# A change to a kernel

A Trainium2 kernel in Tile. Each change is traced through the code before it is run; then its result is given, and at the end why.

## The inputs

From the reference program:

~~~python
D_MODEL = 1024
BATCH = 1
SEQ = 512
DEPTH = 2
DA_HEADS = 4
DA_QK_DIM = 64
DA_V_DIM = 2 * DA_QK_DIM
DA_WIDTH = DA_HEADS * DA_V_DIM
Q_BLOCK = 128
HG_HEADS = 4
HG_K = 128
HG_V = 128
HG_KW = HG_HEADS * HG_K
HG_WIDTH = HG_HEADS * HG_V
HG_CHUNK = 64
SG_GROUPS = 8
SG_CHUNK = 128
SG_WIDTH = D_MODEL
SG_GROUP_DIM = SG_WIDTH // SG_GROUPS
REL_BUCKETS = 32
REL_MAX_DIST = 128
D_FF = -(-8 * D_MODEL // (3 * 256)) * 256
N_EVEN = (DEPTH + 1) // 2
N_ODD = DEPTH // 2
EVEN_SPLITS = (DA_WIDTH, DA_WIDTH, DA_WIDTH, HG_KW, HG_KW, HG_KW, HG_WIDTH, HG_WIDTH)
EVEN_IN = sum(EVEN_SPLITS)
ODD_IN = 2 * SG_WIDTH
EPS = 1e-6
kernel_name = 'hybrid_diffattn_hgrn2_sgu_encoder'
_drawn_inputs = setup_inputs
def setup_inputs(seed: int = 0) -> dict:
    key = jax.random.key(seed)
    ks = jax.random.split(key, 22)
    def nrm(k, shape, scale):
        return jax.random.normal(k, shape, jnp.float32) * scale
    return {
        'x': nrm(ks[0], (BATCH, SEQ, D_MODEL), 1.0),
        'rel_bias': nrm(ks[1], (REL_BUCKETS, DA_HEADS), 0.5),
        'norm_mix': 1.0 + nrm(ks[2], (DEPTH, D_MODEL), 0.02),
        'norm_ffn': 1.0 + nrm(ks[3], (DEPTH, D_MODEL), 0.02),
        'norm_final': 1.0 + nrm(ks[4], (D_MODEL,), 0.02),
        'w_in_even': nrm(ks[5], (N_EVEN, D_MODEL, EVEN_IN), D_MODEL ** -0.5),
        'w_out_even': nrm(ks[6], (N_EVEN, DA_WIDTH + HG_WIDTH, D_MODEL), (DA_WIDTH + HG_WIDTH) ** -0.5),
        'lambda_q1': nrm(ks[7], (N_EVEN, DA_QK_DIM), 0.1),
        'lambda_k1': nrm(ks[8], (N_EVEN, DA_QK_DIM), 0.1),
        'lambda_q2': nrm(ks[9], (N_EVEN, DA_QK_DIM), 0.1),
        'lambda_k2': nrm(ks[10], (N_EVEN, DA_QK_DIM), 0.1),
        'da_subln': 1.0 + nrm(ks[11], (N_EVEN, DA_V_DIM), 0.02),
        'hg_lb_fwd': nrm(ks[12], (N_EVEN, HG_KW), 0.1),
        'hg_lb_bwd': nrm(ks[13], (N_EVEN, HG_KW), 0.1),
        'hg_norm': 1.0 + nrm(ks[14], (N_EVEN, HG_V), 0.02),
        'w_in_odd': nrm(ks[15], (N_ODD, D_MODEL, ODD_IN), D_MODEL ** -0.5),
        'sg_norm': 1.0 + nrm(ks[16], (N_ODD, SG_WIDTH), 0.02),
        'sg_w': nrm(ks[17], (N_ODD, SG_GROUPS, SG_CHUNK, SG_CHUNK), SG_CHUNK ** -0.5),
        'sg_b': 1.0 + nrm(ks[18], (N_ODD, SG_GROUPS, SG_CHUNK), 0.1),
        'w_out_odd': nrm(ks[19], (N_ODD, SG_WIDTH, D_MODEL), SG_WIDTH ** -0.5),
        'w_ffn_in': nrm(ks[20], (DEPTH, D_MODEL, 2 * D_FF), D_MODEL ** -0.5),
        'w_ffn_out': nrm(ks[21], (DEPTH, D_FF, D_MODEL), D_FF ** -0.5),
    }
def setup_inputs(seed=0):
    import zlib
    import numpy as np
    out = dict(_drawn_inputs(seed))
    spreads = {}
    factors = {'norm_ffn': 3.325,
     'norm_final': 23.544,
     'lambda_q2': 6.661,
     'lambda_k2': 8.0,
     'da_subln': 4.415,
     'hg_norm': 6.483,
     'sg_norm': 106.75,
     'lambda_q1': 64.0,
     'lambda_k1': 64.0,
     'sg_b': 21.487}
    for name, (base, spread) in spreads.items():
        noise = np.random.default_rng([zlib.crc32(name.encode()), seed]).standard_normal(out[name].shape)
        drawn = base * np.exp(spread * noise) if base else spread * noise
        out[name] = __import__('jax').numpy.asarray(drawn.astype(out[name].dtype))
    for name, factor in factors.items():
        out[name] = (out[name] * factor).astype(out[name].dtype)
    return out
~~~

## The kernel

This version passes the check below. Lines that stand in the diff are not repeated here, as marked.

~~~python
# ... lines 1 to 3 stand in the diff
from concourse import mybir
from concourse.masks import make_identity
from concourse._compat import with_exitstack
F32 = mybir.dt.float32
F32R = mybir.dt.float32r
U8 = mybir.dt.uint8
AF = mybir.ActivationFunctionType
ALU = mybir.AluOpType
P = 128
S = 512
D = 1024
KC = D // P
NF = 2816 // P
# ... lines 17 to 23 stand in the diff
    tc: tile.TileContext,
    xT: bass.AP,
    we: bass.AP,
    wev: bass.AP,
    woe: bass.AP,
    wo: bass.AP,
    wov: bass.AP,
    woo: bass.AP,
    wfi: bass.AP,
    wfo: bass.AP,
    cols: bass.AP,
    lams: bass.AP,
    rel_bias: bass.AP,
    sgn: bass.AP,
    sgw: bass.AP,
    sgb: bass.AP,
    onehot: bass.AP,
    masks: bass.AP,
    out: bass.AP,
):
# ... lines 44 to 51 stand in the diff
    aux = ctx.enter_context(tc.tile_pool(name="aux", bufs=4, space=bass.MemoryType.PSUM))
# ... lines 53 to 58 stand in the diff
        return sp.tile(list(shape), dt, name=name)
    def pacc(name):
        return acc.tile([P, S], F32, tag="acc", name=name)
    def paux(name):
        return aux.tile([P, S], F32, tag="aux", name=name)
    def f32(ap):
# ... lines 65 to 72 stand in the diff
    plan += [wev[0, i] for i in range(4)]
# ... lines 74 to 92 stand in the diff
        src = plan[i]
        n = src.shape[-1]
        state["next"] += 1
        raw = wp.tile([P, D], F32, tag="raw", name=f"raw{i}")
        nc.sync.dma_start(raw[:, :n], src)
        hi = wp.tile([P, D], F32R, tag="whi", name=f"whi{i}")
        lo = wp.tile([P, D], F32R, tag="wlo", name=f"wlo{i}")
        A.copy(hi[:, :n], raw[:, :n])
        V.tensor_tensor(lo[:, :n], raw[:, :n], f32(hi)[:, :n], ALU.subtract)
        ready.append((hi, lo))
# ... lines 103 to 151 stand in the diff
                dg[:, i].rearrange("p (b c) -> p b c", b=NB),
                ident.rearrange("p (b c) -> p b c", b=1).broadcast_to([P, NB, P]),
# ... lines 154 to 167 stand in the diff
            xp = big(f"x_{self.name}{k}", F32R)
            A.activation(xp[:, 0], h, AF.Copy, scale=g)
            V.scalar_tensor_tensor(out=xp[:, 1], in0=h, scalar=g, in1=f32(xp)[:, 0],
                                   op0=ALU.mult, op1=ALU.subtract)
            self.xs.append(xp)
            self.square(h)
# ... lines 174 to 189 stand in the diff
    make_identity(nc, ident)
    ones = cst.tile([P, 1], F32, name="ones")
    G.memset(ones, 1.0)
    mhalf = cst.tile([P, NB], F32, name="mhalf")
# ... lines 194 to 208 stand in the diff
    G.tensor_copy(maskt, maskf)
    lb = cst.tile([P, 8], F32, name="lb")
    om = cst.tile([P, 8], F32, name="om")
    lraw = colt[:, 42:50]
    le = small("le", (P, 8))
    V.tensor_tensor(le, lraw, lraw, ALU.subtract)
    A.activation(le, le, AF.Exp)
    lr = small("lr", (P, 8))
    V.reciprocal(lr, le)
    V.tensor_tensor(le, le, lr, ALU.mult)
    V.tensor_tensor(lb, le, le, ALU.subtract)
    V.tensor_scalar(om, lb, -1.0, 1.0, ALU.mult, ALU.add)
    lt = tmp("lt", shape=(P, 256))
    nc.sync.dma_start(lt, lams.partition_broadcast(P))
    lprod = tmp("lprod", shape=(P, 128))
    lsum = small("lsum", (P, 2))
    for i in range(2):
        V.tensor_tensor_reduce(lprod[:, i * 64:i * 64 + 64], lt[:, i * 128:i * 128 + 64],
                               lt[:, i * 128 + 64:i * 128 + 128], 1.0, 0.0, ALU.mult, ALU.add,
                               lsum[:, i:i + 1])
    lexp = small("lexp", (P, 2))
    A.activation(lexp, lsum, AF.Exp)
    nlam = cst.tile([P, 1], F32, name="nlam")
    V.tensor_tensor(nlam, lexp[:, 1:2], lexp[:, 0:1], ALU.subtract)
    V.tensor_scalar(nlam, nlam, -0.2, 0.0, ALU.add, ALU.add)
# ... lines 234 to 407 stand in the diff
            mn = small("mn", (P, 2))
# ... lines 409 to 422 stand in the diff
            G.tensor_scalar(es[0], es[0], rs[:, 0:1], 0.0, ALU.mult, ALU.add)
            pr = tmp(f"pr{i}_{h}")
# ... lines 425 to 549 stand in the diff
        d = len(fin)
        n4.square(h)
        c = colt[:, 4 * KC + d:4 * KC + d + 1]
# ... lines 553 to 559 stand in the diff
        nc.sync.dma_start(out[d], fin[d])
def kernel(**inputs):
    import numpy as np
    import concourse.bacc as bacc
    from concourse.bass_utils import run_bass_kernel_spmd
    g = {k: np.asarray(v) for k, v in inputs.items()}
    def tiles(w):
        k, c = w.shape
        return np.ascontiguousarray(
            w.reshape(k // P, P, c // P, P).transpose(2, 1, 0, 3).reshape(c // P, P, k))
    def rows(w):
        return w.reshape(4, 2, P, S).transpose(0, 2, 1, 3).reshape(4, P, 2 * S)
    def col(v):
        return v.reshape(-1, P).T
    wie = g["w_in_even"][0]
    wio = g["w_in_odd"][0]
    cols = np.concatenate(
        [col(g["norm_mix"][0]), col(g["norm_ffn"][0]), col(g["norm_mix"][1]), col(g["norm_ffn"][1]),
         col(g["norm_final"]), col(g["da_subln"][0]), col(g["hg_norm"][0]), col(g["hg_lb_fwd"][0]),
         col(g["hg_lb_bwd"][0])], axis=1)
    lams = np.concatenate([g["lambda_q1"][0], g["lambda_k1"][0], g["lambda_q2"][0], g["lambda_k2"][0]])
    rel = np.arange(D) - (S - 1)
    n = np.abs(rel)
    edges = np.array([12, 16, 23, 32, 46, 64, 91])
# ... lines 584 to 590 stand in the diff
        "we": tiles(wie),
        "wev": np.stack([rows(wie[:, 1024:1536]), rows(wie[:, 3072:3584])]),
        "woe": tiles(g["w_out_even"][0]),
        "wo": tiles(wio[:, :D]),
        "wov": np.stack([rows(wio[:, D:D + S]), rows(wio[:, D + S:])]),
        "woo": tiles(g["w_out_odd"][0]),
        "wfi": np.stack([tiles(w) for w in g["w_ffn_in"]]),
        "wfo": np.stack([tiles(w) for w in g["w_ffn_out"]]),
        "cols": cols,
        "lams": lams,
        "rel_bias": g["rel_bias"],
        "sgn": g["sg_norm"][0],
        "sgw": g["sg_w"][0].transpose(2, 0, 1).reshape(P, D),
        "sgb": g["sg_b"][0].reshape(D),
        "onehot": onehot,
        "masks": masks,
    }
    arrays = {k: np.ascontiguousarray(v) for k, v in arrays.items()}
    nc = bacc.Bacc("TRN2", target_bir_lowering=False, num_devices=1)
    args = [nc.dram_tensor(k, v.shape, mybir.dt.from_np(v.dtype), kind="ExternalInput").ap()
            for k, v in arrays.items()]
    args.append(nc.dram_tensor("outT", (KC, P, S), F32, kind="ExternalOutput").ap())
    with tile.TileContext(nc) as tc:
        encoder_kernel(tc, *args)
    r = run_bass_kernel_spmd(nc, [arrays], core_ids=[0])
    o = r.results[0]["outT"]
    return np.ascontiguousarray(o.reshape(D, S).T).reshape(1, S, D)
~~~

## The check

Each version is built for the chip and then run in the instruction-level simulator with its race detector on. The run must end, and the outputs must be finite and agree with the reference within bounds. A version can fail by a data race, a semaphore race, a deadlock, NaN or inf, wrong values, a read of memory that it has not written, or a refusal by the build. The simulator fills memory that was never written with NaN and refuses most reads of bytes that still belong to an earlier tile. Tile gives a tile its slot at its first write; tiles of one tag take their slots in the order in which the code first writes them, while other ready work may be reordered; a deadlock over slots is found when the kernel is built. The race detector takes semaphore waits and drains, with what follows from them, as order. Queue order serves between TensorE's matmuls and transposes, except in the row-tile case below; on another engine it does not order a compute instruction's write after an earlier compute instruction's read, whatever the distance. It also counts as data races, when nothing orders them, two engines on one PSUM bank and 32-partition quadrant, reads included; two matmuls from different row tiles of one tiling mode into one bank and quadrant; and two Pool instructions in which different Q7 cores both read or both write the same 16 partitions, the cores being counted from each operand's start partition. A wait on an engine's compute instruction covers its earlier compute instructions. Most reads of SBUF or PSUM bytes last written under another tensor's name are refused, padding included.

## Change 1, to the kernel above

~~~diff
--- before.py
+++ after.py
@@ -1,3 +1,4 @@
+from collections import deque
 from contextlib import ExitStack
 import concourse.bass as bass
 import concourse.tile as tile
@@ -17,7 +18,48 @@
 NB = S // P
 EPS = 1e-6
 LOOKAHEAD = 3
-LEVELS = (1, 2, 4, 8, 16, 32, 64, 128, 256)
+N8 = 8
+LEVELS = (1, 2, 4, 8, 16, 32, 64)
+class Flow:
+    def __init__(self):
+        self.t = 0.0
+        self.fill = deque()
+        self.tasks = []
+        self.after = deque()
+    def spend(self, us):
+        self.t += us
+    def task(self, gen, wait=0.0):
+        self.tasks.append([self.t + wait, gen])
+    def when(self, cond, fn):
+        self.after.append((cond, fn))
+        self.settle()
+    def settle(self):
+        while self.after and self.after[0][0]():
+            self.after.popleft()[1]()
+    def advance(self, entry):
+        try:
+            w = next(entry[1])
+            entry[0] = self.t + w
+        except StopIteration:
+            self.tasks.remove(entry)
+        self.settle()
+    def run(self):
+        blocked = None
+        while self.fill or self.tasks:
+            due = [e for e in self.tasks if e[0] <= self.t]
+            if due:
+                self.advance(due[0])
+                continue
+            if self.fill and (blocked is None or blocked()):
+                try:
+                    blocked = next(self.fill[0])
+                except StopIteration:
+                    self.fill.popleft()
+                    blocked = None
+                continue
+            assert self.tasks
+            self.t = min(e[0] for e in self.tasks)
+        assert not self.after
 @with_exitstack
 def encoder_kernel(
     ctx: ExitStack,
@@ -44,8 +86,9 @@
     nc = tc.nc
     cst = ctx.enter_context(tc.tile_pool(name="cst", bufs=1))
     wp = ctx.enter_context(tc.tile_pool(name="wp", bufs=3))
-    bp = ctx.enter_context(tc.tile_pool(name="bp", bufs=34))
-    tp = ctx.enter_context(tc.tile_pool(name="tp", bufs=12))
+    bp = ctx.enter_context(tc.tile_pool(name="bp", bufs=18))
+    hp = ctx.enter_context(tc.tile_pool(name="hp", bufs=N8))
+    tp = ctx.enter_context(tc.tile_pool(name="tp", bufs=11))
     sp = ctx.enter_context(tc.tile_pool(name="sp", bufs=6))
     dp = ctx.enter_context(tc.tile_pool(name="dp", bufs=1, space=bass.MemoryType.DRAM))
     acc = ctx.enter_context(tc.tile_pool(name="acc", bufs=4, space=bass.MemoryType.PSUM))
@@ -53,6 +96,8 @@
     V, A, G, T = nc.vector, nc.scalar, nc.gpsimd, nc.tensor
     def big(name, dt=F32, shape=(P, 2, S)):
         return bp.tile(list(shape), dt, tag="big", name=name)
+    def huge(name, dt):
+        return hp.tile([P, 4, S], dt, tag="huge", name=name)
     def tmp(name, dt=F32, shape=(P, S)):
         return tp.tile(list(shape), dt, tag="tmp", name=name)
     def small(name, shape, dt=F32):
@@ -65,8 +110,17 @@
         return ap.bitcast(F32)
     def blk(ap, b):
         return ap[:, b * P:(b + 1) * P]
-    plan = []
-    plan += [we[m] for m in (12, 16, 20, 13, 17, 21)]
+    flow = Flow()
+    def mm(ps, lhsT, rhs, start, stop):
+        n = 1
+        for d in rhs.shape[1:]:
+            n *= d
+        if rhs.dtype == F32R:
+            flow.spend(0.216 * n / S)
+        else:
+            flow.spend(max(0.1, 0.218 * n / P))
+        T.matmul(ps, lhsT=lhsT, rhs=rhs, start=start, stop=stop)
+    plan = [we[m] for m in (12, 16, 20, 13, 17, 21)]
     plan += [wev[1, i] for i in range(4)]
     plan += [we[m] for m in (14, 18, 22, 15, 19, 23)]
     plan += [we[m] for m in (0, 4, 1, 5)]
@@ -74,19 +128,20 @@
     plan += [we[m] for m in (2, 6, 3, 7)]
     plan += [we[m] for m in (28, 29, 30, 31)]
     plan += [woe[m] for m in range(KC)]
+    pieces = ((0, 8), (8, 16), (16, NF))
     def ffn_plan(l):
         r = []
         for m in range(NF):
             r += [wfi[l, m], wfi[l, NF + m]]
         for d in range(KC):
-            r += [wfo[l, d, :, k0 * P:k1 * P] for k0, k1 in ((0, 8), (8, 16), (16, NF))]
+            r += [wfo[l, d, :, k0 * P:k1 * P] for k0, k1 in pieces]
         return r
     plan += ffn_plan(0)
     plan += [wov[h, i] for h in range(2) for i in range(4)]
     plan += [wo[m] for m in range(KC)]
     plan += [woo[m] for m in range(KC)]
     plan += ffn_plan(1)
-    ready = []
+    ready = deque()
     state = {"next": 0}
     def emit_weight():
         i = state["next"]
@@ -103,49 +158,59 @@
     def weight():
         while len(ready) <= LOOKAHEAD and state["next"] < len(plan):
             emit_weight()
-        return ready.pop(0)
-    def mm3(ps, wt, k, xp, start, stop):
+        return ready.popleft()
+    def steps(ps, wt, k, xp, start, stop):
         hi, lo = wt
-        T.matmul(ps, lhsT=blk(hi, k), rhs=xp[:, 0], start=start, stop=False)
-        T.matmul(ps, lhsT=blk(hi, k), rhs=xp[:, 1], start=False, stop=False)
-        T.matmul(ps, lhsT=blk(lo, k), rhs=xp[:, 0], start=False, stop=stop)
-    def project(xs, name):
+        mm(ps, blk(hi, k), xp[:, 0], start, False)
+        yield
+        mm(ps, blk(hi, k), xp[:, 1], False, False)
+        yield
+        mm(ps, blk(lo, k), xp[:, 0], False, stop)
+        yield
+    def always():
+        return True
+    def project(norm, name, done, cond=always):
         wt = weight()
         ps = pacc(name)
         for k in range(KC):
-            mm3(ps, wt, k, xs[k], k == 0, k == KC - 1)
-        return ps
-    def project_natural(xs, name):
+            while len(norm.xs) <= k:
+                yield lambda: len(norm.xs) > k
+            yield from steps(ps, wt, k, norm.xs[k], k == 0, k == KC - 1)
+        flow.when(cond, lambda: done(ps))
+    def project_natural(norm, name, done, cond=always):
         ps = [pacc(f"{name}{t}") for t in range(NB)]
         for i in range(4):
             hi, lo = weight()
             for j in range(2):
                 k = 2 * i + j
+                while len(norm.xs) <= k:
+                    yield lambda: len(norm.xs) > k
                 wh = hi[:, j * S:(j + 1) * S]
                 wl = lo[:, j * S:(j + 1) * S]
                 for t in range(NB):
-                    xh, xl = blk(xs[k][:, 0], t), blk(xs[k][:, 1], t)
-                    T.matmul(ps[t], lhsT=xh, rhs=wh, start=k == 0, stop=False)
-                    T.matmul(ps[t], lhsT=xh, rhs=wl, start=False, stop=False)
-                    T.matmul(ps[t], lhsT=xl, rhs=wh, start=False, stop=k == KC - 1)
-        return ps
+                    xh, xl = blk(norm.xs[k][:, 0], t), blk(norm.xs[k][:, 1], t)
+                    mm(ps[t], xh, wh, k == 0, False)
+                    yield
+                    mm(ps[t], xh, wl, False, False)
+                    yield
+                    mm(ps[t], xl, wh, False, k == KC - 1)
+                    yield
+        flow.when(cond, lambda: done(ps))
     def split(pair, src):
         A.copy(pair[:, 0], src)
         V.tensor_tensor(pair[:, 1], src, f32(pair)[:, 0], ALU.subtract)
-    def rstat(sq, n, name):
+    def rstat(sqs, n, name):
         ps = paux(f"st_{name}")
         for t in range(NB):
-            T.matmul(ps[:, t:t + 1], lhsT=blk(sq, t), rhs=ones, start=True, stop=True)
+            for i, sq in enumerate(sqs):
+                mm(ps[:, t:t + 1], blk(sq, t), ones, i == 0, i == len(sqs) - 1)
         ms = small("ms", (P, NB))
         V.tensor_scalar(ms, ps[:, 0:NB], 1.0 / n, EPS, ALU.mult, ALU.add)
         r = small("rr", (P, NB))
         G.tensor_tensor(r, ms, mhalf, ALU.pow)
-        return r
-    def spread(r, name):
         rp = small("rp", (P, 2, NB), F32R)
         V.tensor_copy(rp[:, 0], r)
         V.tensor_tensor(rp[:, 1], r, f32(rp)[:, 0], ALU.subtract)
-        ps = paux(f"sp_{name}")
         dg = big(f"dg_{name}", F32R)
         for i in range(2):
             V.tensor_tensor(
@@ -154,14 +219,22 @@
                 f32(rp)[:, i].rearrange("p (b c) -> p b c", c=1).broadcast_to([P, NB, P]),
                 ALU.mult,
             )
-            T.matmul(ps, lhsT=onesr, rhs=dg[:, i], start=i == 0, stop=i == 1)
+        return r, dg
+    def spread(dg, name):
+        ps = paux(f"sp_{name}")
+        for i in range(2):
+            mm(ps, onesr, dg[:, i], i == 0, i == 1)
         return ps
+    rp = ctx.enter_context(tc.tile_pool(name="rp", bufs=2))
     class Norm:
         def __init__(self, gain, name):
             self.gain = gain
             self.name = name
             self.xs = []
             self.sq = None
+            self.n = 0
+            self.R = None
+            self.col = None
         def add(self, h):
             k = len(self.xs)
             g = colt[:, self.gain * KC + k:self.gain * KC + k + 1]
@@ -174,16 +247,21 @@
         def square(self, h):
             sq = tmp(f"sq_{self.name}")
             A.square(sq, h)
+            self.n += 1
             if self.sq is None:
                 self.sq = sq
+            elif self.n < KC:
+                G.tensor_tensor(self.sq, self.sq, sq, ALU.add)
             else:
-                G.tensor_tensor(self.sq, self.sq, sq, ALU.add)
-        def finish(self):
-            self.col = rstat(self.sq, D, self.name)
-            ps = spread(self.col, self.name)
+                flow.task(self.finish(sq), 2.5)
+        def finish(self, sq):
+            self.col, dg = rstat([self.sq, sq], D, self.name)
+            yield 4.0
+            ps = spread(dg, self.name)
             self.R = rp.tile([P, S], F32, tag="R", name=f"R_{self.name}")
             A.copy(self.R, ps)
-    rp = ctx.enter_context(tc.tile_pool(name="rp", bufs=2))
+        def ok(self):
+            return self.R is not None
     colt = cst.tile([P, 50], F32, name="colt")
     nc.sync.dma_start(colt, cols)
     ident = cst.tile([P, P], F32, name="ident")
@@ -194,15 +272,14 @@
     G.memset(mhalf, -0.5)
     onesr = cst.tile([P, P], F32R, name="onesr")
     V.tensor_copy(onesr, ones.broadcast_to([P, P]))
-    norm = Norm(0, "m0")
-    xin = []
+    n0 = Norm(0, "m0")
     for j in range(KC // 2):
         xt = big(f"xin{j}")
         nc.sync.dma_start(xt, xT[j])
         if j == 0:
             emit_weight()
         for i in range(2):
-            norm.add(xt[:, i])
+            n0.add(xt[:, i])
     maskt = cst.tile([P, 7, P], U8, name="maskt")
     maskf = big("maskf", shape=(P, 7, P))
     nc.sync.dma_start(maskf, masks)
@@ -234,174 +311,181 @@
     subln = cst.tile([P, 1], F32, name="subln")
     V.tensor_scalar(subln, colt[:, 40:41], 0.8, 0.0, ALU.mult, ALU.add)
     hgn = colt[:, 41:42]
-    oht = big("oht", shape=(P, D))
-    nc.sync.dma_start(oht[0:32], onehot)
-    rbt = small("rbt", (32, 4))
-    nc.sync.dma_start(rbt, rel_bias)
-    ut = big("ut", shape=(P, D))
-    for i in range(2):
-        ps = paux(f"u{i}")
-        T.matmul(ps[0:4], lhsT=rbt, rhs=oht[0:32, i * S:(i + 1) * S], start=True, stop=True)
-        V.tensor_copy(ut[0:4, i * S:(i + 1) * S], ps[0:4])
-    ud = dp.tile([4, D], F32, name="ud")
-    nc.sync.dma_start(ud, ut[0:4])
     um = dp.tile([4, P, D], F32, name="um")
-    nc.sync.dma_start(um, bass.AP(ud.tensor, ud.offset, [[D, 4], [0, P], [1, D]]))
-    norm.finish()
-    xs, R = norm.xs, norm.R
-    def gla_scores(h):
-        raws = []
-        for n in ("q", "zf", "zb"):
-            ps = project(xs, f"{n}{h}")
-            t = tmp(f"{n}r{h}")
-            V.tensor_tensor(t, ps, R, ALU.mult)
-            raws.append(t)
+    def bias_table():
+        oht = big("oht", shape=(P, D))
+        nc.sync.dma_start(oht[0:32], onehot)
+        rbt = small("rbt", (32, 4))
+        nc.sync.dma_start(rbt, rel_bias)
+        ut = big("ut", shape=(P, D))
+        yield 5.0
+        for i in range(2):
+            ps = paux(f"u{i}")
+            mm(ps[0:4], rbt, oht[0:32, i * S:(i + 1) * S], True, True)
+            V.tensor_copy(ut[0:4, i * S:(i + 1) * S], ps[0:4])
+        ud = dp.tile([4, D], F32, name="ud")
+        nc.sync.dma_start(ud, ut[0:4])
+        nc.sync.dma_start(um, bass.AP(ud.tensor, ud.offset, [[D, 4], [0, P], [1, D]]))
+    flow.task(bias_table(), 20.0)
+    done = set()
+    def gla(h, raws):
+        while h >= 2 and ("gla", h - 2) not in done:
+            yield 1.0
         qr, zf, zb = raws
-        W1, W2, T1 = big(f"W1_{h}"), big(f"W2_{h}"), big(f"T1_{h}")
+        W, TT = huge(f"W_{h}", F32), huge(f"T_{h}", F32)
         for i, z in ((0, zf), (1, zb)):
             c = 4 * i + h
-            A.activation(T1[:, i], z, AF.Sigmoid)
-            kk = W2 if i == 0 else W1
-            A.activation(kk[:, 1], z, AF.Sigmoid, scale=-1.0)
-            G.tensor_scalar(T1[:, i], T1[:, i], om[:, c:c + 1], lb[:, c:c + 1], ALU.mult, ALU.add)
-            G.tensor_scalar(kk[:, 1], kk[:, 1], om[:, c:c + 1], 0.0, ALU.mult, ALU.add)
+            kk = W[:, 1] if i == 0 else W[:, 3]
+            A.activation(TT[:, i], z, AF.Sigmoid)
+            A.activation(kk, z, AF.Sigmoid, scale=-1.0)
+            G.tensor_scalar(TT[:, i], TT[:, i], om[:, c:c + 1], lb[:, c:c + 1], ALU.mult, ALU.add)
+            G.tensor_scalar(kk, kk, om[:, c:c + 1], 0.0, ALU.mult, ALU.add)
         q = tmp(f"qs{h}")
         A.activation(q, qr, AF.Sigmoid)
         V.tensor_tensor(q, q, qr, ALU.mult)
-        V.tensor_tensor(W1[:, 0], q, T1[:, 0], ALU.mult)
-        V.tensor_tensor(W2[:, 0], q, T1[:, 1], ALU.mult)
+        V.tensor_tensor(W[:, 2], q, TT[:, 0], ALU.mult)
+        V.tensor_tensor(W[:, 0], q, TT[:, 1], ALU.mult)
         kfb = tmp(f"kfb{h}")
-        G.tensor_tensor(kfb, W2[:, 1], W1[:, 1], ALU.add)
+        G.tensor_tensor(kfb, W[:, 1], W[:, 3], ALU.add)
+        yield 8.0
         ps = paux(f"id{h}")
         for b in range(NB):
-            T.matmul(blk(ps, b), lhsT=blk(kfb, b), rhs=blk(q, b), start=True, stop=True)
+            mm(blk(ps, b), blk(kfb, b), blk(q, b), True, True)
         att = tmp(f"att{h}")
         A.copy(att, ps)
-        TT = big(f"TT_{h}", shape=(P, D))
-        cur, base, n = T1, 0, S
-        off = 0
-        keep = {}
-        for li, s in enumerate(LEVELS):
-            KQ = big(f"KQ{s}_{h}")
-            def half(w, i, s=s):
-                return w.rearrange("p a (n two s) -> p a n two s", two=2, s=s)[:, :, :, i, :]
-            A.copy(half(KQ, 0), half(W2, 0))
-            A.copy(half(KQ, 1), half(W1, 1))
-            if s <= 64:
+        part = list(W.ap[0])
+        w0 = W.offset
+        t0, n = TT.offset, S
+        nxt = 2 * S
+        def mixed(i, c, n, s):
+            off = w0 + i * S + c
+            return bass.AP(W.tensor, off, [part, [2 * s, n // (2 * s)], [s + 2 * S, 2], [1, s]])
+        def half(i, e, s):
+            return W[:, i:i + 2].rearrange("p a (n two s) -> p a n two s", two=2, s=s)[:, :, :, e, :]
+        for li, s in enumerate(LEVELS + (128,)):
+            if s < P:
+                km = tmp(f"km{s}_{h}")
+                A.copy(km.rearrange("p (n two s) -> p n two s", two=2, s=s), mixed(1, 0, S, s))
+                if s == 1:
+                    yield 1.0
                 ps = paux(f"lv{s}_{h}")
                 for b in range(NB):
-                    T.matmul(blk(ps, b), lhsT=blk(KQ[:, 1], b), rhs=blk(KQ[:, 0], b),
-                             start=True, stop=True)
+                    mm(blk(ps, b), blk(km, b), mixed(0, b * P, P, s), True, True)
                 V.copy_predicated(
                     att.rearrange("p (b c) -> p b c", b=NB),
                     maskt[:, li:li + 1].broadcast_to([P, NB, P]),
                     ps.rearrange("p (b c) -> p b c", b=NB),
                 )
             else:
-                keep[s] = KQ
-            if s == 256:
-                break
-            c0 = cur[:, 0] if cur is T1 else cur[:, base:base + n]
-            step = S if cur is T1 else n
-            part = list(c0.ap[0])
-            te = bass.AP(c0.tensor, c0.offset, [part, [step, 2], [2, n // 2], [0, s]])
-            to = bass.AP(c0.tensor, c0.offset + 1 + step, [part, [-step, 2], [2, n // 2], [0, s]])
-            V.tensor_tensor(half(W1, 1), half(W1, 1), te, ALU.mult)
-            V.tensor_tensor(half(W2, 0), half(W2, 0), to, ALU.mult)
-            if s < 128:
-                nt = TT[:, off:off + n].rearrange("p (a m) -> p a m", a=2)
-                t0 = bass.AP(c0.tensor, c0.offset, [part, [step, 2], [2, n // 2]])
-                t1 = bass.AP(c0.tensor, c0.offset + 1, [part, [step, 2], [2, n // 2]])
-                G.tensor_tensor(nt, t0, t1, ALU.mult)
-                cur, base, n, off = TT, off, n // 2, off + n
-        pairs = []
-        for b in range(NB):
-            ps = paux(f"off{b}_{h}")
-            p1 = b ^ 1
-            oh = 1 - b // 2
-            T.matmul(blk(ps, p1), lhsT=blk(keep[128][:, 1], b), rhs=blk(keep[128][:, 0], p1),
-                     start=True, stop=True)
-            T.matmul(ps[:, oh * 256:oh * 256 + 256], lhsT=blk(keep[256][:, 1], b),
-                     rhs=keep[256][:, 0, oh * 256:oh * 256 + 256], start=True, stop=True)
-            ap = big(f"ap{b}_{h}", F32R)
-            pieces = [(att, b * P, b * P + P)]
-            if b > 0:
-                pieces.append((ps, 0, b * P))
-            if b < NB - 1:
-                pieces.append((ps, b * P + P, S))
-            for src, c0, c1 in pieces:
-                A.copy(ap[:, 0, c0:c1], src[:, c0:c1])
-                V.tensor_tensor(ap[:, 1, c0:c1], src[:, c0:c1], f32(ap)[:, 0, c0:c1], ALU.subtract)
-            pairs.append(ap)
-        return pairs
-    def values(name):
-        ps = project_natural(xs, name)
-        vs = []
-        for t in range(NB):
-            vr = tmp(f"{name}r{t}")
-            A.activation(vr, ps[t], AF.Copy, scale=norm.col[:, t:t + 1])
-            vp = big(f"{name}p{t}", F32R)
-            split(vp, vr)
-            vs.append(vp)
-        return vs
-    def weigh(vs, pairs, h, name):
+                p1 = paux(f"pa_{h}")
+                for b in range(NB):
+                    mm(blk(p1, b), blk(W[:, 3 if b % 2 else 1], b),
+                       blk(W[:, 0 if b % 2 else 2], b ^ 1), True, True)
+                hi = huge(f"ah_{h}", F32R)
+                lo = huge(f"al_{h}", F32R)
+                def diag(x):
+                    return bass.AP(x.tensor, x.offset, [part, [5 * P, NB], [1, P]])
+                def near(x):
+                    return bass.AP(x.tensor, x.offset + P, [part, [10 * P, 2], [3 * P, 2], [1, P]])
+                def put(view, src):
+                    A.copy(view(hi), src)
+                    V.tensor_tensor(view(lo), src, view(f32(hi)), ALU.subtract)
+                put(near, p1.rearrange("p (a b c) -> p a b c", a=2, b=2))
+                put(diag, att.rearrange("p (b c) -> p b c", b=NB))
+            te = bass.AP(TT.tensor, t0, [part, [n, 2], [2, n // 2], [0, s]])
+            to = bass.AP(TT.tensor, t0 + 1 + n, [part, [-n, 2], [2, n // 2], [0, s]])
+            V.tensor_tensor(half(2, 1, s), half(2, 1, s), te, ALU.mult)
+            V.tensor_tensor(half(0, 0, s), half(0, 0, s), to, ALU.mult)
+            if s < P:
+                m = n // 2
+                nt = bass.AP(TT.tensor, TT.offset + nxt, [part, [m, 2], [1, m]])
+                a0 = bass.AP(TT.tensor, t0, [part, [n, 2], [2, m]])
+                a1 = bass.AP(TT.tensor, t0 + 1, [part, [n, 2], [2, m]])
+                G.tensor_tensor(nt, a0, a1, ALU.mult)
+                t0, n, nxt = TT.offset + nxt, m, nxt + 2 * m
+            yield 3.0
+        for e in range(2):
+            p2 = paux(f"pf{e}_{h}")
+            for j in range(2):
+                b = 2 * e + j
+                oh = (1 - e) * 256
+                mm(p2[:, j * 256:j * 256 + 256], blk(W[:, 3 if e else 1], b),
+                   W[:, 0 if e else 2, oh:oh + 256], True, True)
+            def far(x, e=e, oh=oh):
+                return x[:, 2 * e:2 * e + 2, oh:oh + 256]
+            put(far, p2.rearrange("p (a c) -> p a c", a=2))
+        yield 4.0
+        while "vi" not in done:
+            yield 1.0
+        yield from weigh(vals["vi"], hi, lo, h, "b", gla_out)
+        done.add(("gla", h))
+    vals = {}
+    def values(name, norm):
+        def fin(ps):
+            hi, lo = huge(f"{name}h", F32R), huge(f"{name}l", F32R)
+            for t in range(NB):
+                c = norm.col[:, t:t + 1]
+                A.activation(hi[:, t], ps[t], AF.Copy, scale=c)
+                V.scalar_tensor_tensor(out=lo[:, t], in0=ps[t], scalar=c, in1=f32(hi)[:, t],
+                                       op0=ALU.mult, op1=ALU.subtract)
+            vals[name] = (hi, lo)
+            done.add(name)
+        return fin
+    def weigh(vs, hi, lo, h, name, fin):
+        vh, vl = vs
         ps = paux(f"o_{name}{h}")
         for b in range(NB):
-            vh, vl = blk(vs[b][:, 0], h), blk(vs[b][:, 1], h)
-            T.matmul(ps, lhsT=vh, rhs=pairs[b][:, 0], start=b == 0, stop=False)
-            T.matmul(ps, lhsT=vh, rhs=pairs[b][:, 1], start=False, stop=False)
-            T.matmul(ps, lhsT=vl, rhs=pairs[b][:, 0], start=False, stop=b == NB - 1)
+            mm(ps, blk(vh[:, b], h), hi[:, b], b == 0, False)
+            mm(ps, blk(vh[:, b], h), lo[:, b], False, False)
+            mm(ps, blk(vl[:, b], h), hi[:, b], False, b == NB - 1)
         o = tmp(f"or_{name}{h}")
-        A.copy(o, ps)
         sq = tmp(f"os_{name}{h}")
         A.square(sq, ps)
-        r = rstat(sq, P, f"{name}{h}")
-        return o, spread(r, f"{name}{h}")
-    onorm = []
-    opair = []
-    def gla_out(vs, pairs, h):
-        o, ps = weigh(vs, pairs, h, "b")
-        if h % 2 == 0:
-            opair.append(big(f"on{h}"))
-        on = opair[-1][:, h % 2]
+        A.copy(o, ps)
+        yield 2.0
+        _, dg = rstat([sq], P, f"{name}{h}")
+        yield 4.0
+        ps = spread(dg, f"{name}{h}")
+        fin(h, o, ps)
+    ons = {}
+    def gla_out(h, o, ps):
+        if h - h % 2 not in ons:
+            ons[h - h % 2] = big(f"on{h}")
+        on = ons[h - h % 2][:, h % 2]
         V.scalar_tensor_tensor(out=on, in0=o, scalar=hgn, in1=ps, op0=ALU.mult, op1=ALU.mult)
-        onorm.append(on)
-    pend = gla_scores(0)
-    p1 = gla_scores(1)
-    vi = values("vi")
-    gla_out(vi, pend, 0)
-    pend = p1
-    p2 = gla_scores(2)
-    gla_out(vi, pend, 1)
-    p3 = gla_scores(3)
-    gla_out(vi, p2, 2)
-    gla_out(vi, p3, 3)
-    def da_probs(h):
+    mix = {}
+    oas = {}
+    def da_out(h, o, ps):
+        V.scalar_tensor_tensor(out=o, in0=o, scalar=subln, in1=ps, op0=ALU.mult, op1=ALU.mult)
+        if h - h % 2 not in oas:
+            oas[h - h % 2] = huge(f"oa{h}", F32R)
+        pr = oas[h - h % 2][:, 2 * (h % 2):2 * (h % 2) + 2]
+        split(pr, o)
+        mix[h] = pr
+    def da(h, q, k):
+        while h >= 2 and ("da", h - 2) not in done:
+            yield 1.0
         bt = big(f"bt{h}", shape=(P, 896))
         rows = um[h]
         nc.sync.dma_start(bt, bass.AP(rows.tensor, rows.offset + P - 1, [[D - 1, P], [1, 896]]))
-        ps = project(xs, f"dq{h}")
-        q = tmp(f"dq_{h}")
-        V.scalar_tensor_tensor(out=q, in0=ps, scalar=0.125, in1=R, op0=ALU.mult, op1=ALU.mult)
-        Q = big(f"Q_{h}", F32R)
+        QK = huge(f"QK_{h}", F32R)
+        Q, Kh = QK[:, 0:2], QK[:, 2:4]
+        Qf, Kf = f32(QK)[:, 0:2], f32(QK)[:, 2:4]
+        Kl = big(f"Kl_{h}", F32R)
         lo, hi = slice(0, 64), slice(64, 128)
         A.copy(Q[lo, 0], q[lo])
         A.copy(Q[hi, 1], q[hi])
-        V.tensor_tensor(Q[hi, 0], q[lo], f32(Q)[lo, 0], ALU.subtract)
-        V.tensor_tensor(Q[lo, 1], q[hi], f32(Q)[hi, 1], ALU.subtract)
-        ps = project(xs, f"dk{h}")
-        k = tmp(f"dk_{h}")
-        V.tensor_tensor(k, ps, R, ALU.mult)
-        Kh = big(f"Kh_{h}", F32R)
-        Kl = big(f"Kl_{h}", F32R)
+        V.tensor_tensor(Q[hi, 0], q[lo], Qf[lo, 0], ALU.subtract)
+        V.tensor_tensor(Q[lo, 1], q[hi], Qf[hi, 1], ALU.subtract)
         G.memset(f32(Kl)[hi, 0], 0.0)
         G.memset(f32(Kl)[lo, 1], 0.0)
         A.copy(Kh[lo, 0], k[lo])
         A.copy(Kh[hi, 0], k[lo])
         A.copy(Kh[hi, 1], k[hi])
         A.copy(Kh[lo, 1], k[hi])
-        V.tensor_tensor(Kl[lo, 0], k[lo], f32(Kh)[lo, 0], ALU.subtract)
-        V.tensor_tensor(Kl[hi, 1], k[hi], f32(Kh)[hi, 1], ALU.subtract)
+        V.tensor_tensor(Kl[lo, 0], k[lo], Kf[lo, 0], ALU.subtract)
+        V.tensor_tensor(Kl[hi, 1], k[hi], Kf[hi, 1], ALU.subtract)
+        yield 6.0
         probs = []
         for i in range(NB):
             es = []
@@ -409,14 +493,15 @@
             sm = small("sm", (P, 2))
             for m in range(2):
                 ps = paux(f"s{m}_{i}_{h}")
-                T.matmul(ps, lhsT=blk(Q[:, m], i), rhs=Kh[:, m], start=True, stop=False)
-                T.matmul(ps, lhsT=blk(Q[:, m], i), rhs=Kl[:, m], start=False, stop=True)
+                mm(ps, blk(Q[:, m], i), Kh[:, m], True, False)
+                mm(ps, blk(Q[:, m], i), Kl[:, m], False, True)
                 e = tmp(f"e{m}_{i}_{h}")
                 b0 = 384 - i * P
                 V.tensor_tensor_reduce(e, ps, bt[:, b0:b0 + S], -1.0, 0.0, ALU.add, ALU.min,
                                        mn[:, m:m + 1])
                 A.activation(e, e, AF.Exp, bias=mn[:, m:m + 1], scale=-1.0, accum_out=sm[:, m:m + 1])
                 es.append(e)
+                yield 1.0
             rs = small("rs", (P, 2))
             V.reciprocal(rs, sm)
             V.tensor_tensor(rs[:, 1:2], rs[:, 1:2], nlam, ALU.mult)
@@ -425,125 +510,209 @@
             V.scalar_tensor_tensor(out=pr, in0=es[1], scalar=rs[:, 1:2], in1=es[0],
                                    op0=ALU.mult, op1=ALU.add)
             probs.append(pr)
-        pairs = []
+        yield 4.0
+        ph, pl = huge(f"ph_{h}", F32R), huge(f"pl_{h}", F32R)
         for c in range(NB):
             ps = paux(f"pt{c}_{h}")
             for i in range(NB):
+                flow.spend(0.213)
                 T.transpose(out=blk(ps, i), in_=blk(probs[i], c), identity=ident)
-            pt = big(f"pt{c}_{h}", F32R)
-            split(pt, ps)
-            pairs.append(pt)
-        return pairs
-    oa = []
-    def da_out(vs, pairs, h):
-        o, ps = weigh(vs, pairs, h, "a")
-        V.scalar_tensor_tensor(out=o, in0=o, scalar=subln, in1=ps, op0=ALU.mult, op1=ALU.mult)
-        pr = big(f"oa{h}", F32R)
-        split(pr, o)
-        oa.append(pr)
-    p0 = da_probs(0)
-    p1 = da_probs(1)
-    vd = values("vd")
-    da_out(vd, p0, 0)
-    da_out(vd, p1, 1)
-    p2 = da_probs(2)
-    da_out(vd, p2, 2)
-    p3 = da_probs(3)
-    da_out(vd, p3, 3)
-    ob = []
+            A.copy(ph[:, c], ps)
+            V.tensor_tensor(pl[:, c], ps, f32(ph)[:, c], ALU.subtract)
+            yield 0.5
+        yield 2.0
+        while "vd" not in done:
+            yield 1.0
+        yield from weigh(vals["vd"], ph, pl, h, "a", da_out)
+        done.add(("da", h))
+    raw = {}
+    def take(h, n, factor=1.0):
+        def fin(ps):
+            t = tmp(f"{n}r{h}")
+            if factor == 1.0:
+                V.tensor_tensor(t, ps, n0.R, ALU.mult)
+            else:
+                V.scalar_tensor_tensor(out=t, in0=ps, scalar=factor, in1=n0.R,
+                                       op0=ALU.mult, op1=ALU.mult)
+            raw[n, h] = t
+            if n == "zb":
+                flow.task(gla(h, [raw[x, h] for x in ("q", "zf", "zb")]))
+            if n == "dk":
+                flow.task(da(h, raw["dq", h], raw["dk", h]))
+        return fin
+    def gate(h):
+        def fin(ps):
+            g = tmp(f"gr{h}")
+            V.tensor_tensor(g, ps, n0.R, ALU.mult)
+            A.activation(g, g, AF.Silu)
+            G.tensor_tensor(g, g, ons[h - h % 2][:, h % 2], ALU.mult)
+            pr = big(f"ob{h}", F32R)
+            split(pr, g)
+            mix[NB + h] = pr
+        return fin
+    def gla_in(h):
+        for n in ("q", "zf", "zb"):
+            flow.fill.append(project(n0, f"{n}{h}", take(h, n), n0.ok))
+    def da_in(h):
+        flow.fill.append(project(n0, f"dq{h}", take(h, "dq", 0.125), n0.ok))
+        flow.fill.append(project(n0, f"dk{h}", take(h, "dk"), n0.ok))
+    gla_in(0)
+    gla_in(1)
+    flow.fill.append(project_natural(n0, "vi", values("vi", n0), n0.ok))
+    gla_in(2)
+    gla_in(3)
+    da_in(0)
+    da_in(1)
+    flow.fill.append(project_natural(n0, "vd", values("vd", n0), n0.ok))
+    da_in(2)
+    da_in(3)
     for h in range(NB):
-        ps = project(xs, f"g{h}")
-        g = tmp(f"gr{h}")
-        V.tensor_tensor(g, ps, R, ALU.mult)
-        A.activation(g, g, AF.Silu)
-        G.tensor_tensor(g, g, onorm[h], ALU.mult)
-        pr = big(f"ob{h}", F32R)
-        split(pr, g)
-        ob.append(pr)
-    hs = [big(f"h{j}") for j in range(KC // 2)]
-    for j in range(KC // 2):
-        nc.sync.dma_start(hs[j], xT[j])
-    def residual_out(mx, name, nrm, pieces=None):
+        flow.fill.append(project(n0, f"g{h}", gate(h), lambda h=h: ("gla", h) in done))
+    hs = []
+    def load_residual():
+        for j in range(KC // 2):
+            hs.append(big(f"h{j}"))
+            nc.sync.dma_start(hs[j], xT[j])
+        return
+        yield
+    flow.fill.append(load_residual())
+    def residual(d, ps, nrm):
+        hd = hs[d // 2][:, d % 2]
+        V.tensor_tensor(hd, hd, ps, ALU.add)
+        nrm(hd)
+    def out_group(mx, ds, name, nrm):
+        tiles = []
+        for d in ds:
+            tiles.append([d, pacc(f"{name}{d}"), weight(), list(range(KC))])
+        while tiles:
+            for t in tiles:
+                av = [k for k in t[3] if k in mx]
+                if av:
+                    break
+            else:
+                yield lambda: any(k in mx for t in tiles for k in t[3])
+                continue
+            k = av[0]
+            yield from steps(t[1], t[2], k, mx[k], len(t[3]) == KC, len(t[3]) == 1)
+            t[3].remove(k)
+            if not t[3]:
+                tiles.remove(t)
+                residual(t[0], t[1], nrm)
+    def out_proj(mx, name, nrm, first):
+        flow.fill.append(out_group(mx, range(first), name, nrm))
+        for d in range(first, KC):
+            flow.fill.append(out_group(mx, [d], name, nrm))
+    def down(d, gs, name, nrm):
+        ps = pacc(f"{name}{d}")
+        for k0, k1 in pieces:
+            wt = weight()
+            for k in range(k0, k1):
+                while k not in gs:
+                    yield lambda: k in gs
+                yield from steps(ps, (wt[0][:, 0:], wt[1]), k - k0, gs[k], k == 0, k == NF - 1)
+        residual(d, ps, nrm)
+    def ffn(norm, nrm, name):
+        gs, ts, store = {}, {}, {}
+        def gated(m):
+            def fin(ps):
+                t = tmp(f"t{m}{name}")
+                V.tensor_tensor(t, ps, norm.R, ALU.mult)
+                A.activation(t, t, AF.Silu)
+                G.tensor_tensor(t, t, norm.R, ALU.mult)
+                ts[m] = t
+            return fin
+        def upped(m):
+            def fin(ps):
+                t = ts.pop(m)
+                V.tensor_tensor(t, t, ps, ALU.mult)
+                if m < 2 * N8:
+                    if m % 2 == 0:
+                        store[m] = huge(f"g{m}{name}", F32R)
+                    gp = store[m - m % 2][:, 2 * (m % 2):2 * (m % 2) + 2]
+                else:
+                    gp = big(f"g{m}{name}", F32R)
+                split(gp, t)
+                gs[m] = gp
+            return fin
+        for m in range(NF):
+            flow.fill.append(project(norm, f"fg{m}{name}", gated(m), norm.ok))
+            flow.fill.append(project(norm, f"fu{m}{name}", upped(m), norm.ok))
         for d in range(KC):
-            ps = pacc(f"{name}{d}")
-            if pieces is None:
-                wt = weight()
-                for k in range(KC):
-                    mm3(ps, wt, k, mx[k], k == 0, k == KC - 1)
-            else:
-                for k0, k1 in pieces:
-                    wt = weight()
-                    for k in range(k0, k1):
-                        mm3(ps, wt, k - k0, mx[k], k == 0, k == NF - 1)
-            hd = hs[d // 2][:, d % 2]
-            V.tensor_tensor(hd, hd, ps, ALU.add)
-            nrm(hd)
-    def ffn(norm, nrm, name):
-        xs, R = norm.xs, norm.R
-        gs = []
-        for m in range(NF):
-            ps = project(xs, f"fg{m}{name}")
-            t = tmp(f"t{m}{name}")
-            V.tensor_tensor(t, ps, R, ALU.mult)
-            A.activation(t, t, AF.Silu)
-            G.tensor_tensor(t, t, R, ALU.mult)
-            ps = project(xs, f"fu{m}{name}")
-            V.tensor_tensor(t, t, ps, ALU.mult)
-            gp = big(f"g{m}{name}", F32R)
-            split(gp, t)
-            gs.append(gp)
-        residual_out(gs, f"fo{name}", nrm, pieces=((0, 8), (8, 16), (16, NF)))
+            flow.fill.append(down(d, gs, f"fo{name}", nrm))
     n1 = Norm(1, "f0")
-    residual_out(oa + ob, "oe", n1.add)
-    n1.finish()
+    out_proj(mix, "oe", n1.add, 3)
     n2 = Norm(2, "m1")
     ffn(n1, n2.add, "a")
-    n2.finish()
-    xs, R = n2.xs, n2.R
-    sgnt = big("sgnt", shape=(P, D))
-    nc.sync.dma_start(sgnt, sgn.partition_broadcast(P))
-    sgbt = big("sgbt", shape=(P, D))
-    nc.sync.dma_start(sgbt, sgb.partition_broadcast(P))
-    sgwt = big("sgwt", shape=(P, D))
-    nc.sync.dma_start(sgwt, sgw)
-    vg = [big(f"vg{t}", shape=(P, D)) for t in range(NB)]
-    ss = small("ss", (P, 2, NB))
+    odd = {}
+    def odd_load():
+        for n, src in (("sgn", sgn.partition_broadcast(P)), ("sgb", sgb.partition_broadcast(P)), ("sgw", sgw)):
+            odd[n] = big(f"{n}t", shape=(P, D))
+            nc.sync.dma_start(odd[n], src)
+        odd["vg"] = []
+        for i in range(2):
+            v = huge(f"vg{i}", F32).rearrange("p (t a) c -> p t (a c)", t=2)
+            odd["vg"] += [v[:, 0], v[:, 1]]
+        odd["ss"] = small("ss", (P, 2, NB))
+        return
+        yield
+    mx = {}
+    def odd_v(hf):
+        def fin(ps):
+            vg, ss = odd["vg"], odd["ss"]
+            for t in range(NB):
+                vv = vg[t][:, hf * S:(hf + 1) * S]
+                A.activation(vv, ps[t], AF.Gelu, scale=n2.col[:, t:t + 1])
+                scr = tmp(f"scr{hf}{t}")
+                V.tensor_tensor_reduce(scr, vv, vv, 1.0, 0.0, ALU.mult, ALU.add, ss[:, hf, t:t + 1])
+            if hf == 1:
+                sm = small("ssum", (P, NB))
+                V.tensor_tensor(sm, ss[:, 0], ss[:, 1], ALU.add)
+                V.tensor_scalar(sm, sm, 1.0 / D, EPS, ALU.mult, ALU.add)
+                r2 = small("r2", (P, NB))
+                G.tensor_tensor(r2, sm, mhalf, ALU.pow)
+                for half in range(2):
+                    for t in range(NB):
+                        vv = vg[t][:, half * S:(half + 1) * S]
+                        V.scalar_tensor_tensor(out=vv, in0=vv, scalar=r2[:, t:t + 1],
+                                               in1=odd["sgn"][:, half * S:(half + 1) * S],
+                                               op0=ALU.mult, op1=ALU.mult)
+                flow.task(mixer(), 12.0)
+        return fin
+    us = {}
+    def odd_u(g):
+        def fin(ps):
+            u = tmp(f"uo{g}")
+            V.tensor_tensor(u, ps, n2.R, ALU.mult)
+            A.activation(u, u, AF.Gelu)
+            us[g] = u
+        return fin
+    mxs = []
+    def mixer():
+        for g in range(KC):
+            pm = paux(f"mix{g}")
+            for t in range(NB):
+                mm(blk(pm, t), blk(odd["vg"][t], g), blk(odd["sgw"], g), True, True)
+            y = tmp(f"y{g}")
+            V.tensor_tensor(y.rearrange("p (b c) -> p b c", b=NB),
+                            pm.rearrange("p (b c) -> p b c", b=NB),
+                            blk(odd["sgb"], g).rearrange("p (b c) -> p b c", b=1).broadcast_to([P, NB, P]),
+                            ALU.add)
+            while g not in us:
+                yield 0.5
+            V.tensor_tensor(y, y, us.pop(g), ALU.mult)
+            if g % 2 == 0:
+                mxs.append(huge(f"mx{g}", F32R))
+            pr = mxs[-1][:, 2 * (g % 2):2 * (g % 2) + 2]
+            split(pr, y)
+            mx[g] = pr
+            yield 1.0
+    flow.fill.append(odd_load())
     for hf in range(2):
-        ps = project_natural(xs, f"vo{hf}")
-        for t in range(NB):
-            vv = vg[t][:, hf * S:(hf + 1) * S]
-            A.activation(vv, ps[t], AF.Gelu, scale=n2.col[:, t:t + 1])
-            scr = tmp(f"scr{hf}{t}")
-            V.tensor_tensor_reduce(scr, vv, vv, 1.0, 0.0, ALU.mult, ALU.add, ss[:, hf, t:t + 1])
-    sm = small("ssum", (P, NB))
-    V.tensor_tensor(sm, ss[:, 0], ss[:, 1], ALU.add)
-    V.tensor_scalar(sm, sm, 1.0 / D, EPS, ALU.mult, ALU.add)
-    r2 = small("r2", (P, NB))
-    G.tensor_tensor(r2, sm, mhalf, ALU.pow)
-    for t in range(NB):
-        for hf in range(2):
-            vv = vg[t][:, hf * S:(hf + 1) * S]
-            V.scalar_tensor_tensor(out=vv, in0=vv, scalar=r2[:, t:t + 1],
-                                   in1=sgnt[:, hf * S:(hf + 1) * S], op0=ALU.mult, op1=ALU.mult)
-    mx = []
+        flow.fill.append(project_natural(n2, f"vo{hf}", odd_v(hf), n2.ok))
     for g in range(KC):
-        ps = project(xs, f"uo{g}")
-        u = tmp(f"uo{g}")
-        V.tensor_tensor(u, ps, R, ALU.mult)
-        A.activation(u, u, AF.Gelu)
-        pm = paux(f"mix{g}")
-        for t in range(NB):
-            T.matmul(blk(pm, t), lhsT=blk(vg[t], g), rhs=blk(sgwt, g), start=True, stop=True)
-        y = tmp(f"y{g}")
-        V.tensor_tensor(y.rearrange("p (b c) -> p b c", b=NB), pm.rearrange("p (b c) -> p b c", b=NB),
-                        blk(sgbt, g).rearrange("p (b c) -> p b c", b=1).broadcast_to([P, NB, P]), ALU.add)
-        G.tensor_tensor(y, y, u, ALU.mult)
-        pr = big(f"mx{g}", F32R)
-        split(pr, y)
-        mx.append(pr)
+        flow.fill.append(project(n2, f"uo{g}", odd_u(g), n2.ok))
     n3 = Norm(3, "f1")
-    residual_out(mx, "oo", n3.add)
-    n3.finish()
+    out_proj(mx, "oo", n3.add, 2)
     n4 = Norm(4, "fin")
     fin = []
     def last(h):
@@ -553,7 +722,7 @@
         A.activation(h, h, AF.Copy, scale=c)
         fin.append(h)
     ffn(n3, last, "b")
-    n4.finish()
+    flow.run()
     for d in range(KC):
         eng = G if d in (1, 4, 7) else V
         eng.tensor_tensor(fin[d], fin[d], n4.R, ALU.mult)
@@ -584,7 +753,7 @@
     bucket = np.where(rel > 0, 16, 0) + np.where(n < 8, n, 8 + (n[:, None] >= edges[None]).sum(1))
     onehot = (np.arange(32)[:, None] == bucket[None, :]).astype(np.float32)
     t = np.arange(P)
-    masks = np.stack([((t[:, None] // s) ^ (t[None, :] // s)) == 1 for s in LEVELS[:7]], axis=1)
+    masks = np.stack([((t[:, None] // s) ^ (t[None, :] // s)) == 1 for s in LEVELS], axis=1)
     masks = masks.astype(np.float32)
     arrays = {
         "xT": g["x"][0].T.reshape(4, 2, P, S).transpose(0, 2, 1, 3),
~~~

### Trace

1. The hunks in order.
 - Header: `Flow`, a Python-time ordering model; `LEVELS` cut to seven.
 - Pools: `bp` 34→18 slots of 4 KiB, new `hp` 8 slots of 8 KiB, `tp` 12→11.
 - `mm`, plan, `ready` as a deque.
 - Projections become generators; `rstat` takes a list and builds `dg`; `spread` only multiplies.
 - `Norm.square` schedules `finish`.
 - `bias_table`, `gla`, `da` become tasks, with `weigh` run inside the last two; GLA tensors move into `W`, `TT`, `hi`, `lo` of tag `huge`.
 - Output projection, FFN and odd layer become generators with dict operands.
 - `flow.run()` emits everything; masks use all of `LEVELS`.

2. Space. Before: bp 136, tp 24, wp 36, rp 4 KiB, 200 for these four. After: 72 + 64 + 22 + 36 + 4 = 198 KiB. The total shrinks, so it closes. `bt` and `maskf` are 3584 bytes, inside 4 KiB; `[P,4,S]` F32 is 8 KiB. PSUM stays 4 + 4 banks.

3. Does `Flow.run` end? `blocked` is a lambda or None. A blocked fill lets time jump to the next task. `n0.finish` comes due at 2.5 and sets R about 4 later, after `q0`, so `n0.ok` holds back one or two accumulators. The gates wait on `("gla", h)`, whose tasks never wait on a gate. `out_group` waits on `mix` keys from `da` and the gates, `down` on `gs`, and the mixer on `us`, which later fills supply. No Python wait is circular, and `after` empties.

4. Weight order. Fill consumes q,zf,zb of heads 0 and 1 (12,16,20,13,17,21), `vi` (wev[1]), heads 2 and 3, dq/dk 0 and 1 (0,4,1,5), `vd`, 2,6,3,7, gates 28..31, then `woe`: the plan's order. `out_proj(..., 3)` holds three weights at once. Tag `whi` has three slots. Do those groups need a fourth? Their matmuls use only their own three; the lookahead copy of a fourth waits but feeds none of them. Their accumulators take three of four banks. `LOOKAHEAD` already runs past the slots by design.

5. GLA indices. `W` rows are 0 = q·Tb, 1 = k fwd, 2 = q·Tf, 3 = k bwd, so old W2 = rows 0,1 and W1 = rows 2,3. `mixed(0)` reads row 0 at even s-blocks, then steps `s + 2 * S` to row 2 at odd blocks, as KQ did; `mixed(1)` does so for rows 1,3. Steps stay in the partition's row. The rhs has three free dims against a flat output; its count is 128 at every level (64·2·1, 32·2·2, ..., 1·2·64). Whether the builder compares shapes as well as counts is not printed; `mm` multiplies all dims, which fits a count.

6. Products. At s=1, t0 is row 0, n=512, next at 2S, m=256. Then m is 128, 64, ..., 4 at s=64. Used elements: 1024 + 2(256+128+64+32+16+8+4) = 2040, below 2048. At s=128, n=4: `te` is [4,2],[2,2],[0,128] against `half` of 2 blocks of 128. `to` starts at t0+1+n with step -n, so row 0 gets Tb odd and row 1 Tf odd, as before.

7. Assembly. `diag` starts at 0,5P,10P,15P; with row 4P that is block b of row b. `near` gives P,4P,11P,14P: row 0 block 1, row 1 block 0, row 2 block 3, row 3 block 2, matching `b ^ 1`. `p1` takes k row 1 and q row 2 for even b, rows 3 and 0 for odd, as KQ128 mixed them. `far` fills the remaining 256 columns per row, after the s=128 multiply as before. All 2048 columns are written before `weigh` reads them.

8. PSUM flags. `rstat` with two squares runs start, then accumulate, on column t before column t+1 starts. The Trainium skill's PSUM page says `first_mm` clears bits, not data, over the bank; column t is complete by then, so its sum survives. `out_group` interleaves groups, but each `pacc` is its own bank. `start` is given at length KC, `stop` at length 1.

9. Tag `big`, 18 slots. Start: xs 8, xin 4, maskf, dg, oht, ut = 16. Gates: n0.xs 8, two attention heads with bt and Kl 4, ob and on at most about 5 or 6. ob3 reads on2, on0 is dead after gate 1, and the residual loads follow the last xs read. FFN a: n1.xs 8 + hs 4 + g16..g21 6 = 18, exactly full; g21 comes after the last read of xs. During `down`: g 6 + hs 4 + n2.xs 8 = 18, the eighth x after the last matmul; its dg follows when the g tiles are dead. Odd layer: 8 + 4 + 3 + dg = 16.

10. Tag `huge`, 8 slots. Flow times estimated from `spend`: gla0 from 17, gla1 37, `vi` done near 70, gla2 from 95, gla3 from 115, da0 from about 132, gla2's s=128 level near 133. In code order the live tiles there are W2,T2,W3,T3,vih,vil,QK0,hi2,lo2 = 9. Is that a deadlock? lo2 must wait. T2's last readers are the `te`/`to` multiplies at s=128; they need the `p1` matmuls' reads of W done, not lo2, so they are ready work and free T2. QK0 also frees through scores that need no huge tile. Without T2 the count is 8.

11. Later: gla3 at s=128 near 155 has W3,T3,hi3,lo3,vih,vil,ph0,pl0,QK1 = 9, and again T3 goes first, leaving 8. When `vd` lands near 193, gla3 is finished: ph0,pl0,ph1,pl1,vdh,vdl = 6. With da2 and da3: ph, pl twice, vd 2, oa 2 = 8. FFN: g0..g15 fill 8, after `oa` is dead; odd: vg 2 + mx 4.

12. Tag `tmp`, 11 slots. Near 149: three probs, two e, one new pr, att3, km3, or_b2, os_b2, dq1 = 11; dk1 could make 12. The holder or_b2 is released by `gla_out`, needing dg and aux but no new tmp, and os_b2 by `rstat`. So a twelfth would wait rather than close a cycle. FFN and mixer hold few.

13. Aux tiles are written and evacuated without a yield between, so four banks suffice. Acc: `project_natural` takes 4 after earlier ones are evacuated.

14. Attention and the rest. `QK[:, 0:2]` and `[:, 2:4]` have both partition halves written by the same ops as before; Kl's other halves get the memset. `um` is written by `bias_table` near 25, before `bt` reads near 132. `values` computes lo as ps·c − hi, the same quantity. `n0.col` and `n2.col` live among six `rr` slots with few others. The mixer's last multiply moves from Pool to Vector, with both inputs in SBUF at partition 0: legal.

15. Weighing. Indices, weight order, flags and values agree with the earlier version. The riskiest part is the nine huge tiles in code order at s=128; it closes through `V.tensor_tensor(half(2, 1, s), half(2, 1, s), te, ALU.mult)` and its partner, which release `TT` independently of `lo`. What remains is a slot cycle from a time estimate being off, or a shape check on the 4-D rhs. The forecast is a pass.

Verdict before the run: it passes the check (chance of passing: 75 in 100).

### Result

The version passed the check.

## Why change 1 passed

A near version deadlocked:

~~~text
DeadlockException: Deadlock detected!
Tile vg3_5224 (needed by I-5383, InstActivation from kernel.py::661) is waiting for a slot of tag 'big' of pool 'bp' (bufs=18); all of that tag's slots are held by h0_2609, h1_2611, h2_2613, h3_2615, sgbt_5217, sgnt_5215, sgwt_5219, vg0_5221, vg1_5222, vg2_5223, x_m10_4567, x_m11_4658, x_m12_4750, x_m13_4842, x_m14_4934, x_m15_5026, x_m16_5118, x_m17_5210.
Tile whi115_5392 (needed by I-5394, InstTensorCopy from kernel.py::155) is waiting for a slot of tag 'whi' of pool 'wp' (bufs=3); all of that tag's slots are held by whi112_5281, whi113_5316, whi114_5346.
[cut]
~~~

From that version to this one:

~~~diff
--- before.py
+++ after.py
@@ -649,5 +649,8 @@
             odd[n] = big(f"{n}t", shape=(P, D))
             nc.sync.dma_start(odd[n], src)
-        odd["vg"] = [big(f"vg{t}", shape=(P, D)) for t in range(NB)]
+        odd["vg"] = []
+        for i in range(2):
+            v = huge(f"vg{i}", F32).rearrange("p (t a) c -> p t (a c)", t=2)
+            odd["vg"] += [v[:, 0], v[:, 1]]
         odd["ss"] = small("ss", (P, 2, NB))
         return
@@ -684,4 +687,5 @@
             us[g] = u
         return fin
+    mxs = []
     def mixer():
         for g in range(KC):
@@ -697,5 +701,7 @@
                 yield 0.5
             V.tensor_tensor(y, y, us.pop(g), ALU.mult)
-            pr = big(f"mx{g}", F32R)
+            if g % 2 == 0:
+                mxs.append(huge(f"mx{g}", F32R))
+            pr = mxs[-1][:, 2 * (g % 2):2 * (g % 2) + 2]
             split(pr, y)
             mx[g] = pr
~~~

The place where the near version broke is tag `big`, 18 slots, at the start of the odd layer. Held there are eight `n2.xs` tiles, four `hs` and the three constants `sgn`, `sgb`, `sgw`: 15, or 16 if the `dg` of `n2` still lives. The line `v = huge(f"vg{i}", F32).rearrange(...)` puts the four `vg` blocks into two `huge` slots, and `mxs.append(huge(f"mx{g}", F32R))` adds four more, 6 of 8.

The near version took `vg` from `big`: 8 + 4 + 3 + 4 = 19. Its message names exactly these 18 holders, with `vg3_5224` waiting. The xs are still needed by the second `project_natural` and by the `uo` projections. That second pass needs four `acc` banks, one of which waits for the Gelu into `vg3`. The residual `hs` live on, and the constants serve later work. So no holder can be released; the wait on `whi115_5392` is likely a consequence.

The deciding rule comes from the code's `bufs` and the check's slot rule, and the message confirms it: a slot is freed only after its tile's last access. Whether moving only `vg`, with `mx` left in `big`, would suffice is not run.

On a chip. No chip run of this version is shown, and a pass in the simulator leaves that open.

The trace in hindsight. Step 9 decided it: `Odd layer: 8 + 4 + 3 + dg = 16` recounts to 16 of 18, and step 11's `vg 2 + mx 4` to 6 of 8. Steps 10 and 12 rest on time estimates and on other ready work running past a waiting tile; their occupancies are guesses, though the pass settles that neither closes a cycle. Step 5 left open whether the builder accepts the 4-D rhs against a flat output; the pass settles that too. Step 15 ranked the `huge` pool at s=128 as the riskiest place, while the near run broke in `big`, which step 9 had closed.

To carry over. When a change shrinks a pool tag and moves tiles to a wider one, count at each phase boundary the tiles that still have a later reader, and ask whether the new tile's first write is needed before any holder can be released.
